# A change to a kernel

A Trainium2 kernel in raw Bass. Each change is traced through the code before it is run; then its result is given, and at the end why.

## The inputs

From the reference program:

~~~python
D_MODEL = 1024
BATCH = 1
SEQ = 512
DEPTH = 1
CHUNK = 64
EPS = 1e-6
N_BRANCH = 2
CONV_DIM = D_MODEL
CONV_WIDTH = 3
SSM_EXPAND = 2
D_SSM = SSM_EXPAND * D_MODEL
SSM_HEAD_DIM = 64
SSM_HEADS = D_SSM // SSM_HEAD_DIM
SSM_GROUPS = 8
SSM_STATE = 128
SSM_CONV_WIDTH = 4
SSM_CONV_DIM = D_SSM + 2 * SSM_GROUPS * SSM_STATE
DT_MIN = 1e-3
DT_MAX = 1e-1
D_FF = 4 * D_MODEL
N_MOD = 6
GRID_W = 64
CTX_LEN = 256
N_MIXERS = 3
D_FF_2 = 4 * D_MODEL
N_DIRS = 2
GLA_HEADS = 4
GLA_DK = D_MODEL // 2
GLA_DV = D_MODEL
GLA_HK = GLA_DK // GLA_HEADS
GLA_HV = GLA_DV // GLA_HEADS
GLA_IN = 2 * GLA_DK + 2 * GLA_DV
GLA_GATE_RANK = 16
GLA_TAU = 16.0
GLA_CHUNK = 64
MLSTM_HEADS = 4
MLSTM_INNER = 2 * D_MODEL
MLSTM_HD = MLSTM_INNER // MLSTM_HEADS
MLSTM_QKV_BLOCK = 4
MLSTM_N_BLOCKS = MLSTM_INNER // MLSTM_QKV_BLOCK
MLSTM_CONV = 4
MLSTM_CHUNK = 64
POOL_WINDOWS = (2, 4, 8, 16)
POOL_GROUP = D_MODEL // len(POOL_WINDOWS)
_drawn_inputs = setup_inputs
def setup_inputs(seed=0):
    out = dict(first_inputs(seed))
    for name, value in second_inputs(seed + 1).items():
        if name != "x":
            out[name + "_2"] = value
    return out
def setup_inputs(seed=0):
    import zlib
    import numpy as np
    out = dict(_drawn_inputs(seed))
    spreads = {}
    factors = {'ssm_conv_b': 8.0,
     'd_skip': 6.867,
     'ssm_norm_w': 3.193,
     'c_ctx_2': 3.812,
     'ada_b_2': 3.274,
     'norm1_g_2': 6.783,
     'norm2_g_2': 19.283,
     'gla_b_a_2': 5.661,
     'gla_g_head_2': 8.0,
     'final_g_2': 7.805}
    for name, (base, spread) in spreads.items():
        noise = np.random.default_rng([zlib.crc32(name.encode()), seed]).standard_normal(out[name].shape)
        drawn = base * np.exp(spread * noise) if base else spread * noise
        out[name] = jnp.asarray(drawn.astype(out[name].dtype))
    for name, factor in factors.items():
        out[name] = (out[name] * factor).astype(out[name].dtype)
    return out
~~~

## The kernel

This version passes the check below. Parts that the changes do not touch are left out, as marked.

~~~python
import concourse.bass as bass
from concourse import mybir
from contextlib import ExitStack
P = 128
D = 1024
T = 512
TC = 256
TA = T + TC
KT = D // P
SSM_GROUPS = 8
HEADS = 32
CH = 128
NCH = T // CH
NGLA = 4
GV = 256
GC = 64
# ... lines 17 to 23 left out
PHASES = [
    ("ssm0", 6, [0, 1, 2, 3, 0, 1], 1),
# ... lines 26 to 30 left out
    ("conv_out", 4, [0, 1, 2, 3], 2),
    ("w_o", 4, [0, 1, 2, 3], 2),
    ("up1a", 4, [0, 1, 2, 3], 4), ("down1a", 4, [0, 1], 4),
    ("up1b", 4, [0, 1, 2, 3], 4), ("down1b", 4, [0, 1], 4),
    ("gla_q", 4, [0, 1, 2, 3], 1), ("gla_k", 4, [0, 1, 2, 3], 1),
    ("gla_v", 8, [0, 1, 2, 3, 0, 1, 2, 3], 1), ("gla_r", 8, [0, 1, 2, 3, 0, 1, 2, 3], 1),
    ("gla_o", 4, [0, 1, 2, 3], 2),
    ("up2a", 4, [0, 1, 2, 3], 4), ("down2a", 4, [0, 1], 4),
    ("up2b", 4, [0, 1, 2, 3], 4), ("down2b", 4, [0, 1], 4),
]
def phase_table():
    table, unit, used = {}, 0, [0, 0, 0, 0]
    for name, n, banks, steps in PHASES:
        table[name] = dict(u0=unit, n=n, steps=steps, banks=banks, used=list(used),
                           per=[banks.count(b) for b in range(4)])
        unit += n * steps
        for b in range(4):
            used[b] += banks.count(b) * steps
# ... lines 49 to 73 left out
def build(nc, xT, ctxT, units, w_dt, w_a1, w_a2, ada1, ada2, params, consts, gconsts, outT):
# ... lines 75 to 78 left out
    with ctx:
# ... lines 80 to 128 left out
        dwh = dtr.take("dwh", [P, KT * P], f32r)
        dwl = dtr.take("dwl", [P, KT * P], f32r)
# ... lines 131 to 170 left out
        kf = gv.take("kf", [P, NGLA, TA])
        qf = gv.take("qf", [P, NGLA, T])
# ... lines 173 to 185 left out
        kdf = [nc.alloc_sbuf_tensor_at(f"kdf{h}", [P, 2, TA // P - 2, GC], f32,
                                       offset=RM + 6144 if h == 0 else RV + NGLA * TA * 4 + (h - 1) * T * 4)
               for h in range(NGLA)]
# ... lines 189 to 202 left out
        psum = [ctx.enter_context(nc.psum_tensor(f"bank{i}", [P, T], f32)) for i in range(8)]
# ... lines 204 to 210 left out
        epsilons = con[:, CCOL["epsilons"]:CCOL["epsilons"] + 128]
        def pc(name, j=0):
            return par[:, PCOL[name] + j:PCOL[name] + j + 1]
        def pcd(name, j):
            return par[:, bass.ds(PCOL[name] + j, 1)]
        sgs = Region(RV + 8 * 2048, 16384).take("sgs", [P, KT, T])
        w_loaded = [sem(f"w_loaded{i}") for i in range(RAW)]
        w_hi = sem("w_hi")
        w_split = sem("w_split")
        unit_done = sem("unit_done")
        bank_free = [sem(f"bank_free{i}") for i in range(4)]
        in_ld = sem("in_ld"); slab_ld = [sem(f"slab_ld{i}") for i in range(8)]
        x_ld = sem("x_ld")
        def wait(eng, s, v):
            if isinstance(v, int) and v <= 0:
                return
            eng.wait_ge(s, v)
        def run(eng, steps, body, peel_last=False, peel_first=False, after_first=lambda: None, before_last=lambda: None):
            n = steps - (1 if peel_last else 0)
            if peel_first or n == 1:
                body(0)
                after_first()
            if n > 1:
                with eng.Fori(1 if peel_first else 0, n) as it:
                    body(it)
            if peel_last:
                before_last()
                body(steps - 1)
        def split_hi(act, ph, it, k):
            p = PH[ph]
            at = p["u0"] + k + AHEAD
            if isinstance(it, int) and at + it * p["n"] >= UNITS:
                return
            hi_part(act, at, it * (p["n"] // 4) if p["n"] % 4 == 0 else 0)
        def hi_part(act, at, quads):
            act.wait_ge(w_loaded[at % RAW], (quads * 2 + at // RAW + 1) * 16)
            wait(act, unit_done, quads * 4 + at - AHEAD)
            act.activation(whi[:, at % SLOTS, :], wraw[:, at % RAW, :], ACT.Copy).then_inc(w_hi, 1)
        def split_lo(dve, ph, it, k):
            p = PH[ph]
            at = p["u0"] + k + AHEAD
            if isinstance(it, int) and at + it * p["n"] >= UNITS:
                return
            lo_part(dve, at, it * (p["n"] // 4) if p["n"] % 4 == 0 else 0)
        def lo_part(dve, at, quads):
            dve.wait_ge(w_hi, quads * 4 + at + 1)
            dve.tensor_tensor(wlo[:, at % SLOTS, :], wraw[:, at % RAW, :],
                              whi[:, at % SLOTS, :].bitcast(f32), ALU.subtract).then_inc(w_split, 1)
        def wait_unit(eng, ph, it, k):
            p = PH[ph]
            eng.wait_ge(unit_done, it * p["n"] + p["u0"] + k + 1)
        def split_products(pe, out, hi, lo, rhs_hi, rhs_lo, first, last, tiles_ready=None):
            for k in range(KT):
                if tiles_ready is not None:
                    tiles_ready(k)
                wh, wl = hi[:, k * P:(k + 1) * P], lo[:, k * P:(k + 1) * P]
                pe.matmul(out, wh, rhs_hi(k), start=first and k == 0, stop=False)
                pe.matmul(out, wh, rhs_lo(k), start=False, stop=False)
                mm = pe.matmul(out, wl, rhs_hi(k), start=False, stop=last and k == KT - 1)
            return mm
        def pe_unit(pe, ph, it, k, rhs_hi, rhs_lo, out_i=None, first=True, last=True, tiles_ready=None):
            p = PH[ph]
            out_i = k if out_i is None else out_i
            b = p["banks"][out_i]
            pe.wait_ge(w_split, it * p["n"] + p["u0"] + k + 1)
            if first:
                wait(pe, bank_free[b], it * p["per"][b] + p["used"][b] + p["banks"][:out_i].count(b))
# ... lines 278 to 284 stand in the diff
                b, s = p["banks"][u], (p["u0"] + u) % SLOTS
                pe.wait_ge(w_split, p["u0"] + u + 1)
# ... lines 287 to 298 stand in the diff
            return psum[PH[ph]["banks"][i]]
        def freed(ph, i):
            return bank_free[PH[ph]["banks"][i]]
        norm_sem = {s: sem(f"norm_{s}") for s in ("sq", "added", "summed", "rs", "t", "hi", "u")}
        class Norm:
            def __init__(self, order, modulated, x, tok, gain, shift, hi, lo, bank, rs=None):
                self.x, self.n, self.gain, self.shift, self.hi, self.lo, self.bank = x, tok, gain, shift, hi, lo, bank
                self.one, self.all, self.adds, self.mods = order, order * KT, order * (KT - 1), modulated * KT
                self.rs = nrs if rs is None else rs
            def ready(self, eng, tiles):
                eng.wait_ge(norm_sem["u"], self.all + tiles)
            def square(self, act, j, half):
                if not isinstance(j, int) or j >= 2:
                    act.wait_ge(norm_sem["added"], self.adds + j - 1)
                act.activation(nsq[:, half, :self.n], self.x(j), ACT.Square).then_inc(norm_sem["sq"], 1)
            def act(self, act, between=lambda: None, first=0, x_ready=lambda act, j: None):
                for j in range(first, KT):
                    x_ready(act, j)
                    self.square(act, j, j % 2)
                act.wait_ge(norm_sem["summed"], self.one + 1)
                wait(act, norm_sem["u"], self.all)
                self.root(act, self.bank)
                between()
                self.modulate(act)
            def root(self, act, mean):
                n = self.n
                act.activation(self.rs[:, :n], mean[:, :n], ACT.Ln, scale=1.0 / D, bias=eps)
                act.drain()
                act.activation(self.rs[:, :n], self.rs[:, :n], ACT.Exp, scale=-0.5).then_inc(norm_sem["rs"], 1)
            def modulate(self, act):
                for j in range(KT if self.hi is not None else 0):
                    act.wait_ge(norm_sem["t"], self.mods + j + 1)
                    if j >= 2:
                        self.ready(act, j - 1)
                    for dst in (self.hi(j), nsq[:, j % 2, :self.n]):
                        last = act.activation(dst, nt[:, j % 2, :self.n], ACT.Identity, scale=self.gain(j),
                                              bias=self.shift(j))
                    last.then_inc(norm_sem["hi"], 1)
            def pool(self, pool):
                n = self.n
                for j in range(KT - 1):
                    pool.wait_ge(norm_sem["sq"], self.all + j + 1)
                    if j == 0:
                        pool.tensor_copy(nt[:, 0, :n], nsq[:, 0, :n]).then_inc(norm_sem["added"], 1)
                    else:
                        pool.tensor_tensor(nt[:, 0, :n], nt[:, 0, :n], nsq[:, j % 2, :n], ALU.add
                                           ).then_inc(norm_sem["added"], 1)
                    pool.drain()
            def pe(self, pe):
                pe.wait_ge(norm_sem["added"], self.adds + KT - 1)
                pe.matmul(self.bank[:, :self.n], ones, nt[:, 0, :self.n], start=True, stop=False)
                pe.wait_ge(norm_sem["sq"], self.all + KT)
                pe.matmul(self.bank[:, :self.n], ones, nsq[:, 1, :self.n], start=False, stop=True
                          ).then_inc(norm_sem["summed"], 1)
            def dve(self, dve, rs_ready=None, gain=None):
                n = self.n
                dve.wait_ge(norm_sem["rs"], self.one + 1 if rs_ready is None else rs_ready)
                if self.hi is None:
                    for j in range(KT):
                        dve.scalar_tensor_tensor(self.x(j), self.x(j), self.gain(j), self.rs[:, :n],
                                                 ALU.mult, ALU.mult).then_inc(norm_sem["u"], 1)
                    dve.drain()
                    return
                def scaled(j):
                    if gain is None:
                        t = dve.tensor_tensor(nt[:, j % 2, :n], self.x(j), self.rs[:, :n], ALU.mult)
                    else:
                        t = dve.scalar_tensor_tensor(nt[:, j % 2, :n], self.x(j), gain(j), self.rs[:, :n], ALU.mult, ALU.mult)
                    t.then_inc(norm_sem["t"], 1)
                scaled(0)
                scaled(1)
                for j in range(KT):
                    dve.wait_ge(norm_sem["hi"], self.mods + j + 1)
                    dve.tensor_tensor(self.lo(j), nsq[:, j % 2, :n], self.hi(j).bitcast(f32),
                                      ALU.subtract).then_inc(norm_sem["u"], 1)
                    if j + 2 < KT:
                        scaled(j + 2)
                dve.drain()
        def double_square(act, f, j, half=None):
            act.wait_ge(norm_sem["added"], f.adds + j * 2)
            act.activation(nsq[:, 0, :], f.x(j), ACT.Square).then_inc(norm_sem["sq"], 1)
            act.activation(nsq[:, 1, :], f.x(j), ACT.Square, scale=f.gain(j)).then_inc(norm_sem["sq"], 1)
        def double_act(act, f, g):
            act.wait_ge(norm_sem["summed"], f.one + 2)
            act.activation(g.rs[:], g.bank[:], ACT.Ln, scale=1.0 / D, bias=eps_squared)
            act.activation(f.rs[:], f.bank[:], ACT.Ln, scale=1.0 / D, bias=eps)
            act.drain()
            act.activation(g.rs[:], g.rs[:], ACT.Exp, scale=-0.5).then_inc(norm_sem["rs"], 1)
            act.activation(f.rs[:], f.rs[:], ACT.Exp, scale=-0.5).then_inc(norm_sem["rs"], 1)
            g.modulate(act)
        def double_pool(pool, f):
            for j in range(KT - 1):
                for i in range(2):
                    pool.wait_ge(norm_sem["sq"], f.all + 2 * j + i + 1)
                    if j == 0:
                        pool.tensor_copy(nt[:, i, :], nsq[:, i, :]).then_inc(norm_sem["added"], 1)
                    else:
                        pool.tensor_tensor(nt[:, i, :], nt[:, i, :], nsq[:, i, :], ALU.add).then_inc(norm_sem["added"], 1)
                pool.drain()
        def double_pe(pe, f, g):
            def sums(i, half, start):
                pe.matmul(f.bank[:], ones, half(0), start=start, stop=not start)
                pe.matmul(g.bank[:], ones, half(1), start=start, stop=False)
                return pe.matmul(g.bank[:], epsilons, half(0), start=False, stop=not start)
            pe.wait_ge(norm_sem["added"], f.adds + 2 * (KT - 1))
            sums(0, lambda i: nt[:, i, :], True)
            pe.wait_ge(norm_sem["sq"], f.all + 2 * KT)
            sums(1, lambda i: nsq[:, i, :], False).then_inc(norm_sem["summed"], 2)
        def u_h(k):
            return uhi[:, k, :]
        def u_l(k):
            return ulo[:, k, :]
        norm_a = Norm(0, 0, lambda j: x0[:, j, :], T, lambda j: g1s[:, j:j + 1], lambda j: mod[:, j:j + 1],
                      u_h, u_l, psum[6])
        S = {n: sem(n) for n in ("cact", "mod_ps", "mod_acc", "dw_ld", "dw_hi", "dw_lo", "dt_ps", "dt_e", "dt_w", "dt_ln", "dt_ac", "dt_ea", "scr_st", "dt_tp", "dt_tok", "dt_last", "dt_lastd", "dt_done", "dt_nega", "pad0", "cv_a", "cv_d", "cv_s", "y_skip", "z_s", "e_ld0", "e_ld1", "e_ld2", "e_ld3", "e_seg", "e_exp", "eac_ld", "pe_a", "dt_dec", "m_rdy", "pe_b", "b_dve", "f_y", "f_sq", "f_add", "f_pe", "f_ln", "f_rs", "f_n", "f_hi", "f_fin")}
        def pe_a(pe, g, par_, c):
            pe.wait_ge(S["cv_s"], 4 * g + 4)
            if c == 0:
                wait(pe, S["b_dve"], 4 * g)
            b = psum[4 + c % 2]
            wait(pe, S["m_rdy"], 4 * g + c - 1)
            s = slice(c * CH, (c + 1) * CH)
            pe.matmul(b[:, 384:512], bc[:, par_, 0, s], bc[:, par_, 1, s], start=True, stop=True)
            for q in range(2):
                pe.transpose(b[:, q * 128:(q + 1) * 128], xs[:, q, s], ident)
            pe.transpose(b[:, 256:384], bc[:, par_, 0, s], ident).then_inc(S["pe_a"], 1)
        def pe_b(pe, g, par_, c):
            pe.wait_ge(S["m_rdy"], 4 * g + c + 1)
            wait(pe, S["b_dve"], 4 * g + c)
            if c == 0:
                wait(pe, S["f_ln"], g)
            s = slice(c * CH, (c + 1) * CH)
            for h in range(4):
                mm = pe.matmul(psum[6][(h % 2) * 64:(h % 2) * 64 + 64, (h // 2) * CH:(h // 2 + 1) * CH],
                               xdt[:, c % 2, h * 64:(h + 1) * 64], es[:, c, h, :], start=True, stop=True)
            if c > 0:
                for q in range(2):
                    mm = pe.matmul(psum[6][:, 256 + q * CH:256 + (q + 1) * CH], st[:, q * 128:(q + 1) * 128],
                                   bc[:, par_, 1, s], start=True, stop=True)
            if c < NCH - 1:
                mm = pe.matmul(psum[7][:, 0:256], bT[:, c % 2, :], xend[:, c % 2, :], start=True, stop=True)
            mm.then_inc(S["pe_b"], 1)
        def pe_n(pe, g):
            pe.wait_ge(S["f_add"], g + 1)
            pe.wait_ge(S["b_dve"], 4 * g + 4)
            pe.matmul(psum[6][:], ones, sqs[:, 0, :], start=True, stop=True).then_inc(S["f_pe"], 1)
        def pe_slot(pe, k, g, par_, prev):
            q = 1 - par_
# ... lines 447 to 458 left out
        def tail(g):
            return isinstance(g, int) and g == SSM_GROUPS
# ... lines 461 to 504 left out
        def dve_taps(dve, g, par_, k):
            dve.wait_ge(S["cv_a"], 4 * g + k + 1)
            dst = conv_dst(par_, k)
            for tap in range(3):
                last = dve.scalar_tensor_tensor(dst, pads[:, k % 2, tap:tap + T], pcd("ssm_w", 32 * tap + 4 * g + k),
# ... lines 510 to 588 left out
        def pool_group(pool, g):
# ... lines 590 to 616 left out
            if not (isinstance(g, int) and g == 0):
# ... lines 618 to 620 left out
        norm_b = Norm(1, 1, x_tile, T, lambda j: g1s[:, 8 + j:9 + j], lambda j: mod[:, 24 + j:25 + j],
                      u_h, u_l, psum[6])
        norm_f1 = Norm(2, 2, x_tile, T, lambda j: pcd("final_norm", j), None, None, None, psum[6])
        N2 = {n: sem(n) for n in ("x2_ld", "cc_a", "cc_x", "cc_y", "cc_h", "cc_l", "cg_a", "co_d", "mh", "ml", "wo_d", "ada_ld0", "ada_ld1", "ada_ld2", "ada_ld3", "ada_used", "ada_read", "ada_mod", "r_h", "r_l", "dn_d", "out_st")}
        norm_g = Norm(2, 2, x_tile, T, lambda j: g1s[:, 24 + j:25 + j], lambda j: mod[:, 48 + j:49 + j],
                      u_h, u_l, psum[5], rs=mg[:, 0, :])
        norm_c = Norm(4, 3, lambda j: xc[:, j, :], TC, lambda j: g1s[:, 16 + j:17 + j], lambda j: mod[:, 96 + j:97 + j],
                      lambda j: uch[:, j, :], lambda j: ucl[:, j, :], psum[7])
        norm_m = Norm(5, 4, x_tile, T, lambda j: g1s[:, 32 + j:33 + j], lambda j: mod[:, 72 + j:73 + j],
                      u_h, u_l, psum[6])
        norm_f2 = Norm(6, 5, x_tile, T, lambda j: pc("final_2", j), None, None, None, psum[6])
        G = {n: sem(n) for n in ("xc_ld", "gcon_ld", "wa1_ld", "wa1_h", "wa1_l", "az_d", "az_a", "g_k", "v_a", "v_t", "v_d", "wa2_ld", "z_d", "exq", "qs", "za", "zl", "zb", "ex", "kd", "ktp", "ktc", "att_p", "att_d", "o_p", "st_p", "st_d", "o_sq", "o_sum", "o_ln", "o_rs", "o_n", "o_hi", "o_lo", "am0", "go_d")}
# ... lines 633 to 636 left out
        def v_h(k):
            return vhi[:, k, :]
        def v_l(k):
            return vlo[:, k, :]
        def ada_load(pool, laps, src, col0, ks, steps):
            def step(it):
# ... lines 643 to 646 left out
            run(pool, steps, step, peel_first=laps == 0)
        def ada_piece(dve, laps, it, ks, n, accs):
            k, per = ks[n], len(ks) // ARING
            dve.wait_ge(N2[f"ada_ld{n % ARING}"], it * (16 * per) + (laps + n // ARING + 1) * 16)
            for ccol, acc0 in accs:
# ... lines 652 to 655 left out
                else:
                    last = dve.scalar_tensor_tensor(acc, w, c, acc, ALU.mult, ALU.add)
            last.then_inc(N2["ada_used"], 1)
            dve.drain()
        def ada_pe(pe, n):
            pe.wait_ge(N2["ada_used"], ADA_PIECES[n - 1])
            wait(pe, N2["ada_mod"], n - 1)
            for j in range(32):
                mm = pe.matmul(psum[7][:, 256 + j:257 + j], aacc[:, j * P:(j + 1) * P], ones[:, 0:1], start=True, stop=True)
            mm.then_inc(N2["ada_read"], 1)
# ... lines 666 to 671 left out
        def mlp_up_act(act, ph, done):
            def step(it):
# ... lines 674 to 683 left out
            run(act, 4, step, peel_first=done == 0)
        def mlp_up_dve(dve, ph, done, beside=lambda it, k: None):
            def step(it):
# ... lines 687 to 695 left out
            run(dve, 4, step)
        def mlp_down_pe(pe, ph, done, **peel):
            def step(it):
                for k in range(4):
                    half = k % 2
                    pe.wait_ge(N2["r_l"], done + 8 + 8 * half)
                    pe_unit(pe, ph, it, k, lambda t: v_h(t + 8 * half), lambda t: v_l(t + 8 * half), out_i=k // 2,
                            first=half == 0, last=half == 1)
            run(pe, 4, step, **peel)
        def mlp_down_dve(dve, ph, half_b, gate, peel_last=False, beside=lambda it, k: None, **peel):
            def step(it):
# ... lines 707 to 724 left out
            run(dve, 4, step, peel_last, **peel)
        def out_hi(act, ph, square, before=lambda: None):
            def step(it):
                for k in range(4):
                    split_hi(act, ph, it, k)
                    if k % 2 == 0 and not (isinstance(it, int) and it == 0):
                        square(it * 2 - 2 + k // 2, k // 2)
            run(act, 4, step, peel_first=True, peel_last=True, after_first=before)
            for j in (6, 7):
                square(j, j % 2)
        def w_o_hi(act, ph, square):
            for u in range(PH[ph]["n"] * PH[ph]["steps"]):
# ... lines 737 to 741 left out
        def only_hi(act, ph, peel_last=False):
            p = PH[ph]
            def step(it):
                for k in range(p["n"]):
                    split_hi(act, ph, it, k)
            run(act, p["steps"], step, peel_last)
# ... lines 748 to 800 left out
        def keys_dve(dve, h, d):
# ... lines 802 to 804 left out
            first = ez[:].rearrange("p (r a t) -> p r a t", a=2, t=GC)[:, :, d, :]
            dve.tensor_copy(kdf[h][:, d, :, :], first[:, 2:, :])
            dve.drain()
            dve.tensor_tensor(first, first, chunk_decays(h, d, 1 - d), ALU.mult).then_inc(G["kd"], 1)
# ... lines 809 to 814 left out
        def keys_pe(pe, h, d):
            pe.wait_ge(G["kd"], 2 * h + d + 1)
            for i in range(TA // P):
                b = prep_banks(h, d)[i // 4]
                mm = pe.transpose(b[:, (i % 4) * P:(i % 4 + 1) * P], ez[:, i * P:(i + 1) * P], ident)
            mm.then_inc(G["ktp"], 1)
# ... lines 821 to 828 left out
        def att_pe(pe, h):
            def scores(p):
# ... lines 831 to 835 left out
                for d in range(2):
                    at = p * P + (1 - d) * GC
                    mm = pe.matmul(b[d * GC:(d + 1) * GC, 2 * P + d * GC:2 * P + (d + 1) * GC], kdf[h][:, d, p, :],
                                   qd[h % 2][:, d, at:at + GC], start=True, stop=True)
                mm.then_inc(G["att_p"], 1)
            pe.wait_ge(G["zl"], h * 2 + 2)
            scores(0)
            wait(pe, G["o_ln"], h)
            scores(1)
            wait(pe, G["o_n"], h)
            for p in range(4):
# ... lines 847 to 850 left out
                for v in range(2):
                    mm = pe.matmul(psum[6 + v][:, s], head_values(h, 2 + p, v * P, v * P + P), atts[:, p % 2, :],
                                   start=p == 0, stop=False, skip_group_check=True)
                mm.then_inc(G["o_p"], 1)
# ... lines 855 to 873 left out
        def states_pe(pe, h, first, last):
            for s in range(first, last):
# ... lines 876 to 880 left out
                if i >= 2:
                    t = slice((r - 2) * P, (r - 1) * P)
                    pe.wait_ge(G["qs"], h + 1)
                    for v in range(2):
                        mm = pe.matmul(psum[6 + v][:, t], gst[:, d, v * P:(v + 1) * P], qd[h % 2][:, d, t], start=False,
                                       stop=s == 11, skip_group_check=True)
                if i < 5:
                    mm = pe.matmul(psum[4 + d][:, 0:GV], kdT[h % 2][:, d, r, :], head_values(h, r), start=True, stop=True)
                mm.then_inc(G["st_p"], 1)
        def states_dve(dve, h, first, last):
            for s in range(first, last):
# ... lines 892 to 900 left out
        def out_act(act, h):
# ... lines 902 to 907 left out
            act.drain().then_inc(G["o_ln"], 1)
# ... lines 909 to 912 left out
        def out_pe(pe, h):
            pe.wait_ge(G["o_sq"], h + 1)
            pe.wait_ge(G["att_d"], h * 4 + 4)
            for v in range(2):
                mm = pe.matmul(psum[0][:], ones, nsq[:, v, :], start=v == 0, stop=v == 1)
            mm.then_inc(G["o_sum"], 1)
# ... lines 919 to 925 left out
        def out_lo_dve(dve, h):
# ... lines 927 to 929 left out
            dve.drain().then_inc(G["o_lo"], 1)
        def head_pe(pe, h):
            more = h + 1 < NGLA
# ... lines 933 to 946 left out
        def head_act(act, h):
            more = h + 1 < NGLA
# ... lines 949 to 960 left out
        def head_dve(dve, h):
            more = h + 1 < NGLA
# ... lines 963 to 983 left out
        def both(pe, ph, k):
# ... lines 985 to 988 left out
            split_products(pe, psum[b][:], whi[:, s, :], wlo[:, s, :], u_h, u_l, True, True)
# ... lines 990 to 993 left out
        def _(sp):
# ... lines 995 to 1002 left out
            for s in range(RAW):
                sp.dma_start(wraw[:, s, :], units[s]).then_inc(w_loaded[s], 16)
            with sp.Fori(1, UNITS // RAW) as i:
                for s in range(RAW):
                    sp.wait_ge(w_split, i * RAW + s - RAW + 1)
                    sp.dma_start(wraw[:, s, :], units[bass.ds(i * RAW + s, 1)].rearrange("a p n -> (a p) n")
                                 ).then_inc(w_loaded[s], 16)
            for j in range(2):
                norm_f2.ready(sp, 4 * j + 4)
# ... lines 1012 to 1015 left out
        def _(pool):
            pool.memset(pads[:, :, 0:3], 0.0).then_inc(S["pad0"], 1)
            norm_a.pool(pool)
# ... lines 1019 to 1027 left out
            norm_b.pool(pool)
            norm_b.ready(pool, 8)
# ... lines 1030 to 1045 left out
            for h in range(NGLA):
                decayed_pool(pool, h, 0)
                if h + 1 < NGLA:
                    gates(h + 1)
                decayed_pool(pool, h, 1)
            norm_m.pool(pool)
            norm_f2.pool(pool)
        @block.scalar
        def _(act):
            act.wait_ge(in_ld, 32)
            act.activation(c_act[:], par[:, PCOL["c"]:PCOL["c"] + 24], ACT.Silu).then_inc(S["cact"], 1)
            def before_modulation():
                act.wait_ge(S["dw_ld"], 16)
                act.activation(dwh[:], dw[:], ACT.Copy).then_inc(S["dw_hi"], 1)
# ... lines 1060 to 1062 left out
            norm_a.act(act, before_modulation)
            for u in range(1, AHEAD):
                hi_part(act, u, 0)
            act.wait_ge(S["dt_ps"], 1)
# ... lines 1067 to 1097 left out
            ssm(0, "ssm0", 0, 0, 0, False)
            run(act, 3, ssm2)
# ... lines 1100 to 1128 left out
            def conv_out(it):
                for k in range(4):
                    split_hi(act, "conv_out", it, k)
# ... lines 1132 to 1134 left out
            run(act, 2, conv_out)
            act.wait_ge(N2["ada_used"], ADA_PIECES[0])
            def ready_square(norm, sem_, before, square=None):
                def go(j, half):
                    act.wait_ge(sem_, j + (before + 1))
                    (square or norm.square)(act, j, half)
                return go
            w_o_hi(act, "w_o", ready_square(norm_b, N2["wo_d"], 0))
            norm_b.act(act, first=KT)
            mlp_up_act(act, "up1a", 0)
            only_hi(act, "down1a")
            mlp_up_act(act, "up1b", 16)
            out_hi(act, "down1b", ready_square(norm_f1, N2["dn_d"], 0, lambda a, j, half: double_square(a, norm_f1, j)),
                   lambda: act.wait_ge(N2["ada_used"], ADA_PIECES[2]))
            double_act(act, norm_f1, norm_g)
            for k in range(2):
                split_hi(act, "gla_q", 0, k)
            act.wait_ge(G["wa1_ld"], 16)
            act.activation(wa1h[:], wa1[:], ACT.Copy).then_inc(G["wa1_h"], 1)
            norm_g.ready(act, 8)
            act.wait_ge(G["xc_ld"], 16)
            norm_c.act(act)
            for k in range(4):
                if k >= 2:
                    split_hi(act, "gla_q", 0, k)
                wait_unit(act, "gla_q", 0, k)
                act.activation(qf[:, k, :], bank("gla_q", k)[:], ACT.Copy, scale=float(P) ** -0.5)
                act.drain().then_inc(freed("gla_q", k), 1)
# ... lines 1163 to 1196 left out
            for h in range(NGLA):
                head_act(act, h)
            out_act(act, NGLA - 1)
            out_hi_act(act, NGLA - 1)
            w_o_hi(act, "gla_o", ready_square(norm_m, G["go_d"], 0))
            norm_m.act(act, first=KT)
            mlp_up_act(act, "up2a", 32)
# ... lines 1204 to 1206 left out
            norm_f2.act(act, first=KT)
        @block.vector
        def _(dve):
            dve.wait_ge(in_ld, 32)
            dve.wait_ge(S["cact"], 1)
            for k in range(KT):
# ... lines 1213 to 1215 left out
                else:
                    last = dve.scalar_tensor_tensor(macc[:], slabs[k][:], c_act[:, k:k + 1], macc[:], ALU.mult, ALU.add)
# ... lines 1218 to 1221 left out
            dve.tensor_tensor(dwl[:], dw[:], dwh[:].bitcast(f32), ALU.subtract).then_inc(S["dw_lo"], 1)
# ... lines 1223 to 1229 left out
            norm_a.dve(dve)
# ... lines 1231 to 1265 left out
            ssm(0, "ssm0", 0, 0, 0, False)
            run(dve, 3, ssm2)
# ... lines 1268 to 1282 left out
            run(dve, 4, ssm_out)
            k8 = list(range(KT))
            def conv(it):
                for k in range(4):
# ... lines 1287 to 1305 left out
                    if k == 3:
                        at = bass.ds(it, 1)
                        dve.wait_ge(N2["cc_h"], it + 1)
                        dve.tensor_tensor(vlo[:, at, :].rearrange("p a t -> p (a t)"), cy[:],
                                          vhi[:, at, :].rearrange("p a t -> p (a t)").bitcast(f32),
                                          ALU.subtract).then_inc(N2["cc_l"], 1)
# ... lines 1312 to 1316 left out
            def conv_out(it):
                for k in range(4):
                    at = bass.ds(it * 4 + k, 1)
                    m = mg[:, at, :].rearrange("p a t -> p (a t)")
                    split_lo(dve, "conv_out", it, k)
                    wait_unit(dve, "conv_out", it, k)
                    dve.tensor_tensor(ct[:], sgs[:, at, :].rearrange("p a t -> p (a t)"), bank("conv_out", k)[:], ALU.mult)
                    dve.drain().then_inc(freed("conv_out", k), 1)
# ... lines 1325 to 1327 left out
                    dve.tensor_tensor(ulo[:, at, :].rearrange("p a t -> p (a t)"), m,
                                      uhi[:, at, :].rearrange("p a t -> p (a t)").bitcast(f32),
                                      ALU.subtract).then_inc(N2["ml"], 1)
                    dve.drain()
            run(dve, 2, conv_out)
# ... lines 1333 to 1338 left out
            def w_o(it):
                for k in range(4):
                    at = bass.ds(it * 4 + k, 1)
                    x = xr[:, at, :].rearrange("p a t -> p (a t)")
                    split_lo(dve, "w_o", it, k)
                    wait_unit(dve, "w_o", it, k)
                    dve.scalar_tensor_tensor(x, bank("w_o", k)[:], mod[:, bass.ds(it * 4 + 16 + k, 1)], x,
                                             ALU.mult, ALU.add).then_inc(N2["wo_d"], 1)
                    dve.drain().then_inc(freed("w_o", k), 1)
            run(dve, 2, w_o)
            norm_b.dve(dve)
# ... lines 1350 to 1354 left out
            mlp_up_dve(dve, "up1a", 0, two_pieces(16, [(8, 0), (16, 2048)]))
            b2 = PCOL["b_ada_2"]
            beside = two_pieces(22, [(8, -512)])
            mlp_down_dve(dve, "down1a", False, 0, peel_first=True,
                         beside=lambda it, k: None if isinstance(it, int) else beside(it, k),
# ... lines 1360 to 1362 left out
            mlp_down_dve(dve, "down1b", True, 40, peel_first=True,
                         beside=lambda it, k: beside_last(it, k) if isinstance(it, int) else None)
            ada_dve(dve, 3, [(64, 0, 32, b2 + 16)])
            for at, scale, gain in ((16, 104, "norm1"), (24, 56, "norm1"), (32, 80, "norm2")):
                dve.scalar_tensor_tensor(g1s[:, at:at + 8], mod[:, scale:scale + 8], 1.0,
                                         par[:, PCOL[gain]:PCOL[gain] + 8], ALU.add, ALU.mult)
            dve.drain()
            norm_g.dve(dve, norm_f1.one + 1, norm_f1.gain)
            for k in range(2):
                split_lo(dve, "gla_q", 0, k)
            dve.wait_ge(G["wa1_h"], 1)
            dve.tensor_tensor(wa1l[:], wa1[:], wa1h[:].bitcast(f32), ALU.subtract).then_inc(G["wa1_l"], 1)
            norm_f1.dve(dve, norm_f1.one + 2)
            norm_c.dve(dve)
            for k in (2, 3):
                split_lo(dve, "gla_q", 0, k)
            def only_lo(ph):
                p = PH[ph]
                def step(it):
                    for k in range(p["n"]):
                        split_lo(dve, ph, it, k)
                run(dve, p["steps"], step)
            only_lo("gla_k")
            for k in range(9):
                if k < 8:
                    split_lo(dve, "gla_v", 0, k)
                if k >= 1:
                    j = k - 1
                    dve.wait_ge(G["v_t"], j + 1)
                    dve.tensor_copy(vt[:, 0:4, j * P:(j + 1) * P], psum[6][:].rearrange("p (i v) -> p i v", i=4))
                    dve.tensor_copy(vt[:, 4:6, j * P:(j + 1) * P], psum[7][:, :TC].rearrange("p (i v) -> p i v", i=2))
                    dve.drain().then_inc(G["v_d"], 1)
            dve.wait_ge(G["gcon_ld"], 16)
            dve.wait_ge(G["am0"], 1)
            for k in range(8):
                split_lo(dve, "gla_r", 0, k)
                if k == 2:
                    logs_dve(dve, 0, 0)
                if k == 3:
                    keys_dve(dve, 0, 0)
                if k == 5:
                    logs_dve(dve, 0, 1)
                if k == 6:
                    keys_dve(dve, 0, 1)
            for h in range(NGLA):
                head_dve(dve, h)
            out_gated_dve(dve, NGLA - 1)
            out_lo_dve(dve, NGLA - 1)
            def gla_o(it):
                for k in range(4):
                    x = xr[:, bass.ds(it * 4 + k, 1), :].rearrange("p a t -> p (a t)")
                    split_lo(dve, "gla_o", it, k)
                    wait_unit(dve, "gla_o", it, k)
                    dve.scalar_tensor_tensor(x, bank("gla_o", k)[:], mod[:, bass.ds(it * 4 + 64 + k, 1)], x,
                                             ALU.mult, ALU.add).then_inc(G["go_d"], 1)
                    dve.drain().then_inc(freed("gla_o", k), 1)
            run(dve, 2, gla_o)
            norm_m.dve(dve)
            mlp_up_dve(dve, "up2a", 32)
            mlp_down_dve(dve, "down2a", False, 0)
            mlp_up_dve(dve, "up2b", 48)
            mlp_down_dve(dve, "down2b", True, 88, peel_last=True)
            norm_f2.dve(dve)
        @block.tensor
        def _(pe):
            pe.wait_ge(in_ld, 32)
            norm_a.pe(pe)
            pe.wait_ge(S["mod_acc"], 1)
            for j in range(16):
# ... lines 1432 to 1438 stand in the diff
                        pe_unit(pe, ph, it, k0 + k, u_h, u_l)
                    if not prev and k == 1:
                        pe.wait_ge(S["dt_ac"], 1)
                        for a, src in ((0, dd), (1, dac)):
                            for c in range(NCH):
                                mm = pe.transpose(psum[5][:, a * 128 + c * 32:a * 128 + c * 32 + 32],
                                                  src[0:HEADS, c * CH:(c + 1) * CH], ident[0:HEADS, 0:HEADS])
                        mm.then_inc(S["dt_tp"], 1)
                    if not prev and k == 2:
                        pe.wait_ge(S["dt_tok"], 1)
                        pe.matmul(psum[4][:, 0:128], last_row, acT[:].rearrange("p c h -> p (c h)"),
                                  start=True, stop=True).then_inc(S["dt_last"], 1)
                    if not prev and k == 4:
                        pe.wait_ge(S["dt_done"], 1)
                    pe_slot(pe, k, g, par_, prev)
            def ssm2(it):
                ssm(it, "ssm", 0, it * 2 + 1, 1, True)
                ssm(it, "ssm", 6, it * 2 + 2, 0, True)
            ssm(0, "ssm0", 0, 0, 0, False)
            run(pe, 3, ssm2)
            ssm(0, "ssm7", 0, 7, 1, True)
            for k in range(8):
                pe_unit(pe, "gate_ssm", 0, k, u_h, u_l)
                if k < 6:
                    pe_slot(pe, k, 8, 0, True)
            pe.wait_ge(S["f_fin"], SSM_GROUPS)
            def ssm_out(it):
                for k in range(4):
                    half = k % 2
# ... lines 1468 to 1482 stand in the diff
            ada_pe(pe, 1)
# ... lines 1484 to 1495 stand in the diff
            pe.wait_ge(G["wa1_l"], 1)
            split_products(pe, psum[4][:], wa1h[:], wa1l[:], u_h, u_l, True, True)
            split_products(pe, psum[5][:, :TC], wa1h[:], wa1l[:], lambda t: uch[:, t, :], lambda t: ucl[:, t, :],
                           True, True, lambda t: norm_c.ready(pe, t + 1)).then_inc(G["az_d"], 1)
            for k in range(4):
                if k == 0:
                    pe.wait_ge(G["az_a"], 1)
                wait(pe, G["g_k"], k - 1)
                both(pe, "gla_k", k)
            for k in range(9):
                if k < 8:
                    if k < 2:
                        pe.wait_ge(G["g_k"], 3 + k)
                    wait(pe, G["v_a"], k - 1)
                    both(pe, "gla_v", k)
                if k >= 1:
                    j = k - 1
                    pe.wait_ge(G["v_a"], j + 1)
                    wait(pe, G["v_d"], j)
                    for i in range(TA // P):
                        b = psum[6] if i < 4 else psum[7]
                        mm = pe.transpose(b[:, (i % 4) * P:(i % 4 + 1) * P], vf[:, j % 2, i * P:(i + 1) * P], ident)
                    mm.then_inc(G["v_t"], 1)
            pe.wait_ge(G["v_d"], 8)
            for k in range(8):
                pe_unit(pe, "gla_r", 0, k, u_h, u_l)
                if k == 0:
                    gate_pe(pe, 0, 0)
                if k == 3:
                    gate_pe(pe, 0, 1)
                    keys_pe(pe, 0, 0)
                if k == 6:
                    keys_pe(pe, 0, 1)
            for b in range(4):
                pe.wait_ge(bank_free[b], PH["gla_o"]["used"][b])
# ... lines 1531 to 1540 stand in the diff
            norm_f2.pe(pe)
def weight_units(i):
    import numpy as np
    def unit(w, row, col):
        return w[row:row + D, col:col + P].reshape(KT, P, P).transpose(1, 0, 2).reshape(P, KT * P)
    w_in, inner = i["w_in"][0], 2048
    gates, cb, cc, cx, z, xbc = 0, 2048, 3072, 4096, 5120, 7168
    b0, c0 = xbc + inner, xbc + inner + SSM_GROUPS * P
    out = []
    for g in range(SSM_GROUPS):
        cols = [b0 + g * P, c0 + g * P, xbc + 2 * g * P, xbc + (2 * g + 1) * P, z + 2 * g * P, z + (2 * g + 1) * P]
        out += [unit(w_in, 0, c) for c in cols]
    out += [unit(w_in, 0, gates + D + j * P) for j in range(KT)]
    out += [unit(i["w_ssm_out"][0], h * D, j * P) for j in range(KT) for h in range(2)]
    out += [unit(w_in, 0, c + j * P) for j in range(KT) for c in (cc, cx, cb, gates)]
    out += [unit(i["w_conv_out"][0], 0, j * P) for j in range(KT)]
    out += [unit(i["w_o"][0], 0, j * P) for j in range(KT)]
    def mlp(up, down):
        for half in range(2):
            for j in range(16):
                yield unit(up, 0, (16 * half + j) * P)
            for j in range(KT):
                for h in range(2):
                    yield unit(down, (2 * half + h) * D, j * P)
    out += mlp(i["w_up"][0], i["w_down"][0])
    gla = i["gla_w_in_2"][0]
    for at, n in ((0, 4), (512, 4), (1024, 8), (2048, 8)):
        out += [unit(gla, 0, at + j * P) for j in range(n)]
    out += [unit(i["gla_w_o_2"][0], 0, j * P) for j in range(KT)]
    out += mlp(i["mlp_w1_2"][0], i["mlp_w2_2"][0])
    assert len(out) == UNITS
    return np.stack(out)
def packed_params(i):
    import numpy as np
    def cols(v):
        return np.asarray(v).reshape(-1, P).T
    inner = 2048
    conv = np.asarray(i["ssm_conv_w"][0])
    bias = np.asarray(i["ssm_conv_b"][0])
    tiles = []
    for g in range(SSM_GROUPS):
        tiles += [inner + g * P, inner + SSM_GROUPS * P + g * P, 2 * g * P, (2 * g + 1) * P]
    ssm_w = np.stack([conv[tap, t:t + P] for tap in range(4) for t in tiles], axis=1)
    ssm_b = np.stack([bias[t:t + P] for t in tiles], axis=1)
    skip = np.repeat(i["d_skip"][0], 64)
    parts = {
        "b_ada": cols(i["b_ada"][0]), "ln1": cols(i["ln1"][0]), "ln2": cols(i["ln2"][0]),
        "conv_w": cols(i["conv_w"][0]), "ssm_w": ssm_w, "ssm_b": ssm_b, "ssm_norm": cols(i["ssm_norm_w"][0]),
        "d_skip": cols(skip), "dt_bias": np.tile(i["dt_bias"][0], 4)[:, None], "a_log": np.tile(i["a_log"][0], 4)[:, None],
        "final_norm": cols(i["final_norm"]), "c": cols(i["c"][0]), "c_2": cols(i["c_2"][0]), "c_ctx": cols(i["c_ctx_2"]),
        "b_ada_2": cols(i["ada_b_2"][0]), "norm1": cols(i["norm1_g_2"][0]), "norm2": cols(i["norm2_g_2"][0]),
        "b_a": cols(i["gla_b_a_2"][0]), "g_head": cols(i["gla_g_head_2"][0]), "final_2": cols(i["final_g_2"]),
    }
    for name, width in PARAMS:
        assert parts[name].shape == (P, width), (name, parts[name].shape)
    return np.ascontiguousarray(np.concatenate([parts[n] for n, _ in PARAMS], axis=1))
def constants():
    import numpy as np
    f = np.float32
    s, t = np.arange(P)[:, None], np.arange(P)[None, :]
    last = np.zeros((P, P), f)
    last[P - 1] = 1.0
    con = [np.eye(P, dtype=f), np.ones((P, P), f), last, np.where(t >= s, 0.0, -1e30).astype(f),
           np.broadcast_to((np.arange(T) % CH != 0).astype(f), (P, T)), np.full((P, 1), EPS, f),
           np.full((P, 1), EPS * EPS, f), np.full((P, P), EPS, f)]
    same = s // GC == t // GC
    at = np.arange(TA) % GC
# ... lines 1608 to 1610 left out
def kernel(**inputs):
# ... lines 1612 to 1621 left out
    arrays = {
        "xT": np.ascontiguousarray(i["x"][0].T),
        "ctxT": np.ascontiguousarray(i["ctx_2"][0].T),
        "units": weight_units(i),
# ... lines 1626 to 1641 left out
~~~

## The check

Each version is built for the chip and then run in the instruction-level simulator with its race detector on. The run must end, and the outputs must be finite and agree with the reference within bounds. A version can fail by a data race, a semaphore race, a deadlock, NaN or inf, wrong values, a read of memory that it has not written, or a refusal by the build. The simulator fills memory that was never written with NaN and refuses most reads of bytes that still belong to an earlier tile.

## Change 1, to the kernel above

~~~diff
--- before.py
+++ after.py
@@ -278,7 +278,8 @@
             s = (p["u0"] + k) % SLOTS
             mm = split_products(pe, psum[b][:], whi[:, s, :], wlo[:, s, :], rhs_hi, rhs_lo, first, last, tiles_ready)
             mm.then_inc(unit_done, 1)
-        def pe_first_units(pe, ph, norm, units=2, extra=None):
+        def pe_first_units(pe, ph, ready, units=2, extra=None, rhs_hi=None, rhs_lo=None):
+            rhs_hi, rhs_lo = rhs_hi or u_h, rhs_lo or u_l
             p = PH[ph]
             outs = [extra] if extra is not None else []
             for u in range(units):
@@ -287,12 +288,12 @@
                 wait(pe, bank_free[b], p["used"][b])
                 outs.append((psum[b], whi[:, s, :], wlo[:, s, :], unit_done))
             for k in range(KT):
-                norm.ready(pe, k + 1)
+                ready(pe, k + 1)
                 for out, hi, lo, done in outs:
                     wh, wl = hi[:, k * P:(k + 1) * P], lo[:, k * P:(k + 1) * P]
-                    pe.matmul(out[:], wh, u_h(k), start=k == 0, stop=False)
-                    pe.matmul(out[:], wh, u_l(k), start=False, stop=False)
-                    mm = pe.matmul(out[:], wl, u_h(k), start=False, stop=k == KT - 1)
+                    pe.matmul(out[:], wh, rhs_hi(k), start=k == 0, stop=False)
+                    pe.matmul(out[:], wh, rhs_lo(k), start=False, stop=False)
+                    mm = pe.matmul(out[:], wl, rhs_hi(k), start=False, stop=k == KT - 1)
                     if k == KT - 1:
                         mm.then_inc(done, 1)
         def bank(ph, i):
@@ -1432,7 +1433,7 @@
                 mm = pe.matmul(psum[7][:, 256 + j:257 + j], macc[:, j * P:(j + 1) * P], ones[:, 0:1], start=True, stop=True)
             mm.then_inc(S["mod_ps"], 1)
             pe.wait_ge(S["dw_lo"], 1)
-            pe_first_units(pe, "ssm0", norm_a, 1, (psum[4], dwh, dwl, S["dt_ps"]))
+            pe_first_units(pe, "ssm0", norm_a.ready, 1, (psum[4], dwh, dwl, S["dt_ps"]))
             def ssm(it, ph, k0, g, par_, prev):
                 for k in range(6):
                     if prev or k > 0:
@@ -1468,15 +1469,15 @@
                     pe_unit(pe, "ssm_out", it, k, lambda t: v_h(t + 8 * half), lambda t: v_l(t + 8 * half),
                             out_i=k // 2, first=half == 0, last=half == 1)
             run(pe, 4, ssm_out)
-            def plain(ph, hi, lo, norm=None):
+            def plain(ph, hi, lo, ready=None):
                 p = PH[ph]
                 def step(it):
-                    first = norm is not None and isinstance(it, int)
+                    first = ready is not None and isinstance(it, int)
                     if first:
-                        pe_first_units(pe, ph, norm)
+                        pe_first_units(pe, ph, ready, rhs_hi=hi, rhs_lo=lo)
                     for k in range(2 if first else 0, p["n"]):
                         pe_unit(pe, ph, it, k, hi, lo)
-                run(pe, p["steps"], step, peel_first=norm is not None)
+                run(pe, p["steps"], step, peel_first=ready is not None)
             plain("conv", u_h, u_l)
             pe.wait_ge(N2["cc_l"], 8)
             plain("conv_out", v_h, v_l)
@@ -1484,12 +1485,12 @@
             pe.wait_ge(N2["ml"], 8)
             plain("w_o", u_h, u_l)
             norm_b.pe(pe)
-            plain("up1a", u_h, u_l, norm_b)
+            plain("up1a", u_h, u_l, norm_b.ready)
             mlp_down_pe(pe, "down1a", 0, peel_first=True, after_first=lambda: ada_pe(pe, 2))
             plain("up1b", u_h, u_l)
             mlp_down_pe(pe, "down1b", 16, peel_last=True, before_last=lambda: ada_pe(pe, 3))
             double_pe(pe, norm_f1, norm_g)
-            pe_first_units(pe, "gla_q", norm_g)
+            pe_first_units(pe, "gla_q", norm_g.ready)
             for k in (2, 3):
                 pe_unit(pe, "gla_q", 0, k, u_h, u_l)
             norm_c.pe(pe)
@@ -1531,10 +1532,9 @@
             for h in range(NGLA):
                 head_pe(pe, h)
             out_pe(pe, NGLA - 1)
-            pe.wait_ge(G["o_lo"], NGLA)
-            plain("gla_o", u_h, u_l)
+            plain("gla_o", u_h, u_l, lambda e, n: e.wait_ge(G["o_lo"], (n + 1) // 2))
             norm_m.pe(pe)
-            plain("up2a", u_h, u_l, norm_m)
+            plain("up2a", u_h, u_l, norm_m.ready)
             mlp_down_pe(pe, "down2a", 32)
             plain("up2b", u_h, u_l)
             mlp_down_pe(pe, "down2b", 48)
~~~

### Trace

1. The hunks, in order.
 - `pe_first_units` takes a callable `ready` in place of `norm`, and takes `rhs_hi`/`rhs_lo` defaulting to `u_h`/`u_l`. Banks, slots and `unit_done` stay the same.
 - Its k loop calls `ready(pe, k + 1)` and multiplies with the passed operands.
 - The `ssm0` call passes `norm_a.ready`.
 - `plain` takes `ready` and forwards `hi`, `lo`.
 - `up1a` and `gla_q` pass `norm_b.ready` and `norm_g.ready`.
 - `gla_o` loses `pe.wait_ge(G["o_lo"], NGLA)`. It now peels its first step through `pe_first_units`, with waits on `G["o_lo"]` of `(n + 1) // 2`; this touches banks 0 and 1, `uhi`, `ulo`, `whi` and `wlo`. `up2a` passes `norm_m.ready`.

2. Callable and defaults. `norm_a.ready` is a bound method taking `(eng, tiles)`, and `ready(pe, k + 1)` supplies both. For `ssm0`, `gla_q`, `up1a` and `up2a` the operands are still `u_h` and `u_l`, so the emitted instructions match the earlier ones. The `extra` tuple for `psum[4]` still uses the u tiles. Nothing changes there.

3. Peeling of `gla_o`. The phase is `("gla_o", 4, [0, 1, 2, 3], 2)`. `run(pe, 2, step, peel_first=True)` gives n = 2, `body(0)`, then `Fori(1, 2)`. With it = 0, `pe_first_units` handles u = 0 and 1, then `pe_unit` handles k = 2 and 3. The looped trip handles four units. `unit_done` rises twice at k = 7, then once per unit, for a total of 8 as before. Unit 0's increment comes from the earlier matmul, and Vector's `wait_unit` values still name the right units. This closes.

4. Do the two open accumulations share a bank? Units 0 and 1 use `psum[0]` and `psum[1]`, each opened by its own `start=k == 0`. The Trainium skill's PSUM page limits the bit clearing to one bank, so neither clears the other's partial sum. This closes.

5. Values of the new wait. k = 0 gives n = 1 and value 1; k = 1 gives n = 2 and value 1; k = 2 and 3 give 2; k = 4 and 5 give 3; k = 6 and 7 give 4. A head has GV = 256 channels, which is two tiles of 128, so tiles 2h and 2h+1 need `o_lo` at h + 1. `out_lo_dve` ends with `dve.drain().then_inc(G["o_lo"], 1)` once per head. The subtraction body is left out, but the printed count fits two tiles per head. The low part needs the high part, so the operand reads are gated head by head.

6. Which waits remain in front of the first matmul into `psum[0]`? `pe_first_units` prints the `w_split` wait and `wait(pe, bank_free[b], p["used"][b])`. The latter was already made before the heads: `pe.wait_ge(bank_free[b], PH["gla_o"]["used"][b])`. It says that the `gla_r` results left the bank, and it says nothing about what the heads put there later. The `w_split` wait concerns the weights of the unit. It is made by `split_lo`, which runs AHEAD units early, so units at the start of `gla_o` are split during `gla_r`. Neither one orders the final head's bank use.

7. Who uses bank 0 just before? The preceding call is `out_pe(pe, NGLA - 1)`. It waits for `o_sq` at 4 and `att_d` at 16, then issues `pe.matmul(psum[0][:], ones, nsq[:, v, :], start=v == 0, stop=v == 1)` for v = 0 and 1, and increments `G["o_sum"]` to 4. So head 3's sum of squares sits over all 512 columns of `psum[0]`. Its consumer is Scalar in `out_act(act, NGLA - 1)`, whose printed end is `act.drain().then_inc(G["o_ln"], 1)`. The body of that function is left out, but the sum has no other home than `psum[0]`, and `o_ln` is the name of the logarithm read from it. Elsewhere the code treats `o_ln` as the release of that bank: `wait(pe, G["o_ln"], h)` stands between the first two score groups of the next head.

8. Trip through the last head. After `out_pe(3)` TensorE issues the `gla_o` k = 0 step. `ready(pe, 1)` asks for `o_lo` >= 1. Head 0's low part was produced heads ago, and for head 3 the attention waits in `att_pe` already ask for `o_ln` >= 3 and `o_n` >= 3. Is `o_ln` >= 4 asked for anywhere on TensorE after `out_pe(3)`? The printed code between them holds no such wait. The first `o_lo` value that implies head 3's logarithm has been read is 4, and it is asked for only at k = 6, after six k steps have written `psum[0]`.

9. What did the removed line carry? `pe.wait_ge(G["o_lo"], NGLA)` required head 3's low part. That part follows the high part, the gating, the root and the logarithm, so Scalar had finished reading `psum[0]` before `gla_o` overwrote it. Removing it takes away this bank order along with the operand order. Only the operand order was replaced.

10. Can the order come from TensorE itself? The unit's first matmul follows the sum matmul in program order, and the skill says matmuls complete in order. That orders the writes but not Scalar's read. Scalar must see `o_sum` at 4, which rises only when the sum matmul completes, while TensorE already has the next matmul with `start=True` on the same bank behind it. The write can collide with or precede the Ln read. The skill's PSUM page says two engines on one bank and quadrant at once raise a collision, and hardware does not arbitrate it.

11. Other banks. Bank 1 is written by unit 1, and its head uses are in left-out lines (score banks). Banks 6 and 7 hold the head outputs that are still being read, and `gla_o` does not touch them. `norm_m.pe` writes `psum[6]` only after `added` reaches its count, which needs Scalar squares issued after the final head's output work. That side closes.

12. Weighing. The operand waits are exact, the counts are right and no cycle appears. The overwrite of `psum[0]` while head 3's sum awaits Scalar is unordered on every schedule. Wrong values could follow from it, but the detector would meet the unordered pair first. The forecast is a data race on PSUM bank 0.

Verdict before the run: it fails with a data race (chance of passing: 4 in 100).

### Result

The version failed with a data race.

~~~text
PsumBankConflict: PSUM bank conflict (core 0): Activation READ(bank0) and the earlier PE WRITE(bank0) both use PSUM bank 0, partitions 0-31, and nothing orders them: the earlier instruction is PE instruction #6144 and engine Activation is only synchronized with PE instructions through #6141.
Prior Instruction I-10110 :  PE Matmult out=[dt.float32@bank0_set:[[512, 128], [1, 512]]] in=[dt.float32r@uhi_60_set:[[4096, 128], [1, 512]], dt.float32r@wlo_59_set:[[4096, 128], [1, 128]]] start_tensor_calc=False stop_tensor_calc=False tile_size=(128, 128) tile_position=(0, 0) 
Current Instruction I-2597 : ACT Activation wait:S[o_sum]>=4 out=[dt.float32@nrs_67_set:[[512, 128], [1, 512]]] in=[dt.float32@bank0_set:[[512, 128], [1, 512]], dt.float32@con_50_set+1024:[[1154, 128], [1, 1]], 0.00390625, 0] func=ActivationFunctionType.Ln 
~~~

## Trying a fix

Step 8 found this fault. The current instruction, Activation's Ln I-2597 waiting for `o_sum` >= 4, reads bank0; the prior one, PE matmul I-10110 (#6144), is the opening `gla_o` unit's write. Activation is synchronized with PE only through #6141.

~~~diff
--- before.py
+++ after.py
@@ -1533,4 +1533,5 @@
                 head_pe(pe, h)
             out_pe(pe, NGLA - 1)
+            pe.wait_ge(G["o_ln"], NGLA)
             plain("gla_o", u_h, u_l, lambda e, n: e.wait_ge(G["o_lo"], (n + 1) // 2))
             norm_m.pe(pe)
~~~

The drain that raises `o_ln` to 4 follows the Ln read of bank 0, so the first `gla_o` write now comes after it. Scalar needs only `o_sum` at 4, already issued, so no cycle arises. The waits on `o_lo` per head stay. The remaining risk is bank 1, whose last readers are in left-out lines; `att_d` at 16 likely covers them. Chance of passing: 88 in 100.

The patched version failed with a data race.

~~~text
RaceCondition: Single-core race (core 0)
READ(whi_58) without proper synchronization with prior op WRITE(whi_58) which is Activation instruction #793, but this READ is only synchronized with Activation instructions through #792.
Prior Instruction I-2607 : ACT Activation wait:S[unit_done]>=209 out=[dt.float32r@whi_58_set:[[4096, 128], [1, 1024]]] in=[dt.float32@wraw_57_set:[[2048, 128], [1, 1024]], 0, 1, 0] func=ActivationFunctionType.Copy  update:S[w_hi]++1
Current Instruction I-10226 :  PE Matmult wait:S[o_lo]>=1 out=[dt.float32@bank0_set:[[512, 128], [1, 512]]] in=[dt.float32r@uhi_60_set:[[4096, 128], [1, 512]], dt.float32r@whi_58_set:[[4096, 128], [1, 128]]] start_tensor_calc=True stop_tensor_calc=False tile_size=(128, 128) tile_position=(0, 0) 
~~~

### A second try, on top of the first

The `bank0` conflict is gone; a second fault that it hid now shows. PE I-10226 opens bank 0 with `o_lo` >= 1, a wait that only `pe_first_units` makes at k = 0. Activation #793 (I-2607) writes `whi` after `unit_done` >= 209. By the table `gla_o` starts at unit 208, so unit 208 has already finished: this is a second pass of `pe_first_units`. `run` emits `body(0)`, then `Fori(1, 2)`, whose single trip likely hands the body the integer 1. The test `isinstance(it, int)`, now active for `gla_o`, is then true again. That pass uses `p["u0"]` and waits for `w_split` of 209, where trip 1 needs 213. The repair must restrict the early units to trip 0; `up1a` and `up2a` loop over three trips and stay as they were.

~~~diff
--- before.py
+++ after.py
@@ -1473,5 +1473,5 @@
                 p = PH[ph]
                 def step(it):
-                    first = ready is not None and isinstance(it, int)
+                    first = ready is not None and isinstance(it, int) and it == 0
                     if first:
                         pe_first_units(pe, ph, ready, rhs_hi=hi, rhs_lo=lo)
~~~

Trip 1 now goes through `pe_unit` for all four units, with `w_split` from 213 to 216 and `bank_free` one higher per bank, whether `it` is an integer or a register. `unit_done` still rises eight times over the phase. The wait for `o_ln` stays. What could still fail is a left-out reader of bank 1, or a different cause for the repeated pass; both look unlikely. Chance of passing: 92 in 100.

The patched version passed the check.

The run confirms both edits together in the simulator; the version was not run on a chip. The patch cures both faults and keeps the waits on `o_lo` per head. It gives up only the early start of `gla_o` before `o_ln` reaches 4. "By the table `gla_o` starts at unit 208" rests on partly left-out rows, but `weight_units` gives 208 too. The integer from `Fori(1, 2)` stays inferred; the pass agrees.

## Why change 1 failed

Two engines must be ordered on one PSUM bank and quadrant, by the message and the Trainium skill's PSUM page. In the kernel before, the wait for `o_lo` at `NGLA` covered this bank too, since head 3's low part comes after its logarithm. `bank_free` counts the earlier phases' results, not the sum.

The second fault's rule is that a first-trip path cannot be selected by the type of the loop variable alone where the loop has a single remaining trip. `pe_first_units` takes no trip number, so a second pass repeats the first pass's `w_split` and `bank_free` waits, too low for units 4 and 5 of the phase; units 6 and 7 go through `pe_unit` with the trip number. Before the change `gla_o` passed no `norm`, so `first` was false whatever `it` was.

By the skill page a chip would be harmed by the first fault: an overlap raises `PSUM_COLLISION` and colliding reads mostly return wrong data, and an earlier overwrite destroys the sum. Not run on a chip.

The trace in hindsight. The forecast was right for the first run. Step 8 decided it, by finding no wait for `o_ln` at 4 between `out_pe(3)` and the first `gla_o` matmul; steps 7 and 9 supplied the reader and the lost order. Step 3 is false in "then once per unit" and "This closes": by the second run, the looped trip went through `pe_first_units` again, so `unit_done` would rise twice together at k = 7 in that trip too. The total of 8 for `unit_done` hides this, since either path raises it four times a trip. Step 12's "The operand waits are exact" misses the weight operand of that trip.

Steps 7 and 9 inferred the `Ln` read and the chain to `o_lo` from left-out bodies; the first message confirms the read of bank 0 into `nrs`. The pass of the patched version, which keeps `(n + 1) // 2`, supports step 5's two tiles per head in the simulator, and shows that step 11's open bank 1 raised nothing there once `o_ln` is awaited.

To carry over. When a wait that covers a whole phase is replaced by waits per operand tile, list what else it ordered, above all the last reader of each PSUM bank that the phase's first matmul overwrites; a bank counter does not by itself cover a use that comes after the increments it counts. When a phase gains a peeled first step, select it by the trip number, not by the type of the loop variable alone, and trace a loop with a single remaining trip as well.
